# A change to a kernel

A Trainium2 kernel in raw Bass. Each change is traced through the code before it is run; then its result is given, and at the end why.

## The inputs

From the reference program:

~~~python
D_MODEL = 1024
BATCH = 1
SEQ = 256
DEPTH = 2
DEC_BATCH = 8
DEC_SEQ = 8
PAST_LEN = 2048
PAGE_SIZE = 128
SSD_HEAD_DIM = 64
SSD_WIDTH = D_MODEL
SSD_HEADS = SSD_WIDTH // SSD_HEAD_DIM
SSD_GROUPS = 2
SSD_STATE = 128
CONV_WIDTH = 4
CONV_DIM = SSD_WIDTH + 2 * SSD_GROUPS * SSD_STATE
SSD_CHUNK = 128
RET_HEADS = 4
RET_WIDTH = D_MODEL
RET_V_DIM = RET_WIDTH // RET_HEADS
RET_QK_DIM = RET_V_DIM // 2
RET_CHUNK = 128
ROPE_BASE = 10000.0
MIX_WIDTH = SSD_WIDTH + RET_WIDTH
IN_SIZES = (SSD_WIDTH, CONV_DIM, SSD_HEADS, RET_HEADS * RET_QK_DIM, RET_HEADS * RET_QK_DIM, RET_WIDTH, RET_WIDTH)
IN_DIM = SSD_WIDTH + CONV_DIM + SSD_HEADS + 2 * RET_HEADS * RET_QK_DIM + 2 * RET_WIDTH
N_MEM = 256
XA_HEADS = 4
XA_HEAD_DIM = D_MODEL // XA_HEADS
N_EGROUPS = 4
EXPERTS_PER_GROUP = 4
N_EXPERTS = N_EGROUPS * EXPERTS_PER_GROUP
TOP_K = 2
EXPERT_FF = D_MODEL // 2
RMS_EPS = 1e-6
kernel_name = 'hymba_ssd_retention_hmoe_decode_step'
~~~

The reference program's inputs, by name, type and shape:

~~~text
x_prompt: float32 [1, 256, 1024]
x_sample: float32 [8, 8, 1024]
mem_prompt: float32 [1, 256, 1024]
state_ssm: float32 [2, 8, 16, 64, 128]
state_conv: float32 [2, 8, 3, 1536]
state_ret: float32 [2, 8, 4, 128, 256]
cache_mem_k: float32 [2, 8, 256, 4, 256]
cache_mem_v: float32 [2, 8, 256, 4, 256]
norm_mix: float32 [2, 1024]
w_in: float32 [2, 1024, 5648]
conv_w: float32 [2, 4, 1536]
conv_b: float32 [2, 1536]
dt_bias: float32 [2, 16]
a_log: float32 [2, 16]
d_skip: float32 [2, 16]
ssd_gain: float32 [2, 1024]
ret_gain: float32 [2, 1024]
w_out: float32 [2, 2048, 1024]
norm_mem: float32 [2, 1024]
w_mq: float32 [2, 1024, 1024]
w_mk: float32 [2, 1024, 1024]
w_mv: float32 [2, 1024, 1024]
w_mo: float32 [2, 1024, 1024]
norm_ffn: float32 [2, 1024]
w_rg: float32 [2, 1024, 4]
b_rg: float32 [2, 4]
w_re: float32 [2, 1024, 16]
b_re: float32 [2, 16]
w_gate: float32 [2, 16, 1024, 512]
w_up: float32 [2, 16, 1024, 512]
w_down: float32 [2, 16, 512, 1024]
norm_final: float32 [1024]
~~~

## The kernel

This version passes the check below. Parts that the changes do not touch are left out, as marked.

~~~python
from contextlib import ExitStack
import numpy as np
import concourse.bass as bass
from concourse import mybir
F32 = mybir.dt.float32
ACT = mybir.ActivationFunctionType
ALU = mybir.AluOpType
AX = mybir.AxisListType
P = 128
DEPTH = 2
D = 1024
KD = D // P
SEQ = 256
DB, DS = 8, 8
NS = DB * DS
T = SEQ + NS
PAST = 2048
H, HD, G, N = 16, 64, 2, 128
CW = 4
CC = 12
RH, DK, DV = 4, 128, 256
M = 256
XH = 4
EG, EPG = 4, 4
E = 16
# ... lines 26 to 31 left out
BANK = 512
TOK0 = [0, 128, 256]
TOKN = [128, 128, 64]
SLAB = KD * P
QUAD = 4 * SLAB
RING = 3
Q_V, Q_K, Q_Q, Q_XBC, Q_DT, Q_Z, Q_G = 0, 2, 3, 4, 7, 8, 10
# ... lines 39 to 56 left out
XOUT = XW - (CW - 1)
# ... lines 58 to 69 left out
PARAMS = [("norm_mix", KD), ("norm_mem", KD), ("norm_ffn", KD), ("norm_final", KD), ("ssd_gain", KD),
          ("ret_gain", KD), ("d_skip", KD), ("conv_b", CC), ("conv_w", CC * CW), ("dt_bias", 1), ("a_log", 1),
          ("route_b", EG + E), ("route_w", KD * (EG + E))]
PAT, PN = layout_of(PARAMS)
# ... lines 74 to 82 left out
    half = DK // 2
# ... lines 84 to 98 left out
    scale = DK ** -0.5
# ... lines 100 to 114 left out
def build(nc, stream, params, consts, x_in, mem_in, y_out, st_out, conv_out, mk_out, mv_out):
    with ExitStack() as ctx:
        def sb(name, *shape):
            return ctx.enter_context(nc.sbuf_tensor(name, [P, *shape], F32))
        def sem(name):
            return ctx.enter_context(nc.semaphore(name))
        ring = sb("ring", RING, QUAD)
        cst = sb("cst", CN)
        par = sb("par", DEPTH, PN)
# ... lines 124 to 126 left out
        work = sb("work", work_n)
        states_out = sb("states_out", 2, 2048)
        rstd = sb("rstd", T)
        head_rows = sb("head_rows", 2, T)
        dt_row, acum_row = head_rows[:, 0, :], head_rows[:, 1, :]
        squares = head_rows
# ... lines 133 to 145 left out
        psum = ctx.enter_context(nc.psum_tensor("psum", [P, 8, BANK], F32))
        def view(tensor, at, *shape):
            n = int(np.prod(shape))
            v = tensor[:, at:at + n]
            if len(shape) == 1:
                return v
            names = "abcde"[:len(shape)]
            return v.rearrange(f"p ({' '.join(names)}) -> p {' '.join(names)}",
                               **{k: s for k, s in zip(names, shape)})
        zv = view(work, 0, KD, T)
# ... lines 156 to 165 left out
        b_tok = view(work, 19268, 3, G * N)
# ... lines 167 to 172 stand in the diff
        q_dec_s = hflat[:, 1280:1536].rearrange("p (h t) -> p h t", h=RH)
# ... lines 174 to 182 left out
        vt_mem = view(work, 16196, KD, M)
        v_mem = view(work, 0, 2, D)
        q_all = view(work, 2048, KD, T)
# ... lines 186 to 195 left out
        hidden = view(work, 9280, 4 * P)
# ... lines 197 to 202 stand in the diff
        gate_row = view(work, 7040, T)
# ... lines 204 to 217 left out
        sel = view(work, R0 + 220, 3, E)
        ranked = view(work, R0 + 270, 3, E)
# ... lines 220 to 222 left out
        most = view(work, R0 + 382, 1)
# ... lines 224 to 226 left out
        def k_(name, n, rows_=P, at=0):
            return cst[0:rows_, CAT[name] + at:CAT[name] + at + n]
        ident, ones = k_("ident", P), k_("ones", P)
# ... lines 230 to 234 left out
        s_acc = sem("s_acc")
# ... lines 236 to 241 stand in the diff
        s_rotated = sem("s_rotated")
# ... lines 243 to 291 left out
        s_vt = sem("s_vt")
        s_vtout = sem("s_vtout")
        s_mkstore = sem("s_mkstore")
        s_mvstore = sem("s_mvstore")
        s_q = sem("s_q")
        s_qout = sem("s_qout")
# ... lines 298 to 306 left out
        s_ottout = sem("s_ottout")
# ... lines 308 to 313 stand in the diff
        s_ht = sem("s_ht")
        s_htout = sem("s_htout")
        s_cnt = sem("s_cnt")
# ... lines 317 to 348 left out
        s_tstore = sem("s_tstore")
# ... lines 350 to 356 stand in the diff
            return ring[:, q % RING, :]
        def tok(t):
            return slice(TOK0[t], TOK0[t] + TOKN[t])
        def cols(t):
            return slice(TILE0[t], TILE0[t] + LN[t])
# ... lines 362 to 375 left out
        def _(sp):
            sp.dma_start(cst[:, 0:FIRST], consts[:, 0:FIRST]).then_inc(s_const, 16)
            sp.dma_start(x[:], x_in).then_inc(s_const, 16)
            sp.dma_start(par[:], params.rearrange("l p n -> p l n")).then_inc(s_const, 16)
# ... lines 380 to 402 left out
        def _(pe):
# ... lines 404 to 406 left out
            def first(ins):
                for sm in riding:
                    ins.then_inc(sm, 1)
                riding.clear()
                return ins
            def sums_of_squares(L, k):
                done = (L * NNORM + k) * KD
                if k == 0:
                    for j in range(KD):
                        pe.wait_ge(s_sq, done + j + 1)
                        mm = pe.matmul(psum[:, SUM_BANK[k], 0:T], ones, h[:, j, :], start=(j == 0), stop=(j == KD - 1))
                else:
                    pe.wait_ge(s_acc, (L * 2 + k) * (KD - 2))
                    pe.matmul(psum[:, SUM_BANK[k], 0:T], ones, rstd[:], start=True, stop=False)
# ... lines 421 to 430 stand in the diff
                        first(mm)
                return mm
            def transposes(outs_ins):
                for o, i in outs_ins:
                    mm = pe.transpose(o, i, ident[0:i.shape[0], 0:i.shape[0]])
                return mm
            def turned_rows(out, src, t):
                if t < 2:
                    return pe.transpose(out, src[:, cols(t)], ident)
                for j in range(4):
                    own = TILE0[t] + j * DS
                    mm = pe.matmul(out[32 * j:32 * j + DS, :], src[:, own:own + DS], ident, start=True, stop=True,
# ... lines 443 to 476 stand in the diff
                    if j == 0:
                        first(mm)
                mm.then_inc(s_proj, 1)
                n_proj += 1
# ... lines 481 to 527 left out
                def broadcast(step):
# ... lines 529 to 533 left out
                    pe.matmul(psum[:, (5, 7)[step % 2], 0:BANK], ones[0:H, :], rows[0:H, :], start=True, stop=True)\
# ... lines 535 to 541 stand in the diff
                    for _ in range(chunks):
# ... lines 543 to 547 left out
                        products(out, w, (c % 4) * SLAB, P, mem).then_inc(s_mkv, 1)
# ... lines 549 to 576 left out
                for step in range(10):
# ... lines 578 to 580 left out
                    if step < KD:
                        project(Q_G, [step], banks=2)
                        if step == KD - 1:
                            turn_late(0)
                            turn_late(1)
# ... lines 586 to 592 stand in the diff
                            pe.wait_ge(s_exp, L * 10 + 9)
# ... lines 594 to 617 left out
                for t in range(3):
# ... lines 619 to 626 left out
                    if t < 2:
                        for r in range(RH):
                            for e in range(2):
                                o = psum[:, 2 + r // 2, (r % 2) * 2 * P + e * P:(r % 2) * 2 * P + (e + 1) * P]
                                mm = pe.matmul(o, v_tok[:, t, r * DV + e * P:r * DV + (e + 1) * P],
                                               decays[:, 0, r * P:(r + 1) * P], start=True, stop=(t == 0),
                                               skip_group_check=True)
                                if t == 1:
                                    mm = pe.matmul(o, states_out[:, 0, 1024 + r * DV + e * P:1024 + r * DV + (e + 1) * P],
                                                   decays[:, 1, r * P:(r + 1) * P], start=False, stop=True,
                                                   skip_group_check=True)
# ... lines 638 to 654 left out
                def from_states(k):
# ... lines 656 to 661 left out
                    for i in range(RH if ret else G):
                        width = DV if ret else BANK
                        src = q_dec_s[:, i, :] if ret else xbc[:, 10 + i, tok(2)]
                        for j in range(4):
                            own = gb * LG + j * DS
                            a = j * 1024 + i * width
                            mm = pe.matmul(psum[32 * j:32 * j + DS, 5 + i * width // BANK,
                                                i * width % BANK:i * width % BANK + width],
                                           src[:, own:own + DS], w[:, a:a + width], start=True, stop=True,
                                           skip_group_check=True)
# ... lines 672 to 724 left out
                for r in range(RH):
                    mm = pe.matmul(psum[:, (2, 3, 5, 6)[r], 0:T], ones, h[:, 2 * r, :], start=True, stop=True)
                    if r == 0:
                        first(mm)
# ... lines 729 to 734 stand in the diff
                        pe.wait_ge(s_xadd, L * 16 + j - 3)
                    for i in range(2 * KD):
                        if j == 0 and i % KD == 0:
                            pe.wait_ge(s_mix, L * 2 + i // KD + 1)
                        a = (j % 2) * 2 * SLAB + i * P
                        src = xbc[:, i, :] if i < KD else kq[:, i - KD, :]
                        mm = pe.matmul(psum[:, j % 4, 0:T], w[:, a:a + P], src, start=(i == 0), stop=(i == 15))
                        if i == 0:
                            first(mm)
# ... lines 744 to 758 stand in the diff
                        w = quad(pe, L, Q_MQ[hp])
                        if c >= 4:
# ... lines 761 to 766 stand in the diff
                    for t in range(2):
# ... lines 768 to 795 left out
                def turn_probs(hp):
                    for i in range(XT):
                        u = 4 * hp + i
                        pe.wait_ge(s_prob, L * 8 + u + 1)
                        if hp == 0:
                            pe.wait_ge(s_qout, L * KD + 4 + i + 1)
# ... lines 802 to 856 left out
                for c in range(KD):
# ... lines 858 to 860 left out
# ... lines 861 to 898 stand in the diff
# ... lines 899 to 960 left out
                pe.wait_ge(s_htout, (L + 1) * 6)
# ... lines 962 to 997 left out
                with pe.Else():
# ... lines 999 to 1005 stand in the diff
                    mm = pe.transpose(psum[0:E, 5, TOK0[t]:TOK0[t] + TOKN[t]],
                                      spilt_gates[0:TOKN[t], t, :], ident[0:TOKN[t], 0:TOKN[t]])
# ... lines 1008 to 1034 left out
        def _(act):
            def square(L, k, j):
                if k == 0:
                    dst = h[:, j, :]
                else:
                    dst = squares[:, j % 2, :]
                    if j >= 2:
                        act.wait_ge(s_acc, (L * 2 + k - 1) * (KD - 2) + max(1, j - 2))
                act.activation(dst, x[:, j, :], ACT.Square, scale=D ** -0.5).then_inc(s_sq, 1)
                if j == KD - 2:
                    warm()
            def warm():
                act.activation(table[0:1, 0:1], k_("eps", 1, 1), ACT.Ln)
            def inverse_rms(L, k):
                act.wait_ge(s_sum, L * NNORM + k + 1)
                act.activation(rstd[:], psum[:, SUM_BANK[k], 0:T], ACT.Ln, bias=k_("eps", 1))
                act.drain()
                act.activation(rstd[:], rstd[:], ACT.Exp, scale=-0.5).then_inc(s_rstd, 1)
            def mixer(L):
                if L == 0:
# ... lines 1055 to 1061 stand in the diff
                    for _ in range(chunks):
                        c = n_mem
                        act.wait_ge(s_mkv, L * 16 + c + 1)
                        dst = k_mem[:, c, :] if c < KD else vt_mem[:, c - KD, :]
                        src = psum[:, 0, 0:M] if c < 2 else psum[:, 4, M:2 * M]
                        act.activation(dst, src, ACT.Copy).then_inc(s_mkvout, 1)
                        n_mem += 1
                nt = 0
                def evac(dst, func=ACT.Copy, rows_=P, banks=4):
                    nonlocal n_evac
                    act.wait_ge(s_proj, L * 45 + n_evac + 1)
                    act.activation(dst, psum[0:rows_, n_evac % banks, 0:T], func).then_inc(s_evac, 1)
                    n_evac += 1
                def turned(dst, width):
                    nonlocal nt
                    if nt < 12 or nt % 2 == 0:
# ... lines 1078 to 1085 stand in the diff
                    act.wait_ge(s_proj, L * 45 + n_evac + 1)
                    b = n_evac % 4
                    act.activation(raw[:, c, CW - 1:XS0], psum[:, b, 0:SEQ], ACT.Copy)
                    act.activation(raw[:, c, XS0:XW].rearrange("p (b j) -> p b j", b=DB)[:, :, CW - 1:],
                                   psum[:, b, SEQ:T].rearrange("p (b j) -> p b j", b=DB), ACT.Copy)\
                        .then_inc(s_evac, 1)
# ... lines 1092 to 1094 left out
                act.activation(dt_tmp[0:H, 2, :], dt_tmp[0:H, 1, :], ACT.Exp, scale=-1.0).then_inc(s_dta, 1)
# ... lines 1096 to 1128 left out
                def late(i):
                    act.wait_ge(s_late, L * 3 + i + 1)
                    dst, src = ((x_last[:, 0:BANK], psum[:, 2, :]), (x_last[:, BANK:], psum[:, 3, :]),
                                (b_last, psum[:, 1, 0:G * N]))[i]
                    act.activation(dst, src, ACT.Copy).then_inc(s_lateout, 1)
                for step in range(10):
                    t, i = place_of(step)
                    n = LN[t]
                    hb, banks = heads_of(t)
# ... lines 1138 to 1152 left out
                    if step == 4:
                        act.wait_ge(s_cs, L * 2 + 1)
                        act.activation(states_out[:, 0, 0:1024].rearrange("p (a b) -> p a b", a=2),
                                       psum[:, 2:4, :], ACT.Copy).then_inc(s_csout, 1)
# ... lines 1157 to 1167 left out
                for t in range(3):
# ... lines 1169 to 1177 left out
                    if t == 0:
                        act.wait_ge(s_kv, L * 2 + 1)
                        act.activation(states_out[:, 0, 1024:2048].rearrange("p (a b) -> p a b", a=2),
                                       psum[:, 0:2, :], ACT.Copy).then_inc(s_kvout, 1)
# ... lines 1182 to 1196 left out
                act.activation(h[:, :, tok(2)], xbc[:, 0:KD, tok(2)], ACT.Square, scale=DV ** -0.5).then_inc(s_sq6, 1)
# ... lines 1198 to 1200 left out
                act.activation(h[:], kq[:], ACT.Square, scale=DV ** -0.5).then_inc(s_sq6, 1)
                act.activation(rstd6[:, 0:2, :], psum[:, 0:2, 0:T], ACT.Ln, bias=k_("eps", 1))
                act.drain()
                act.activation(rstd6[:, 0:2, :], rstd6[:, 0:2, :], ACT.Exp, scale=-0.5).then_inc(s_rstd6, 1)
                memory(1)
                act.wait_ge(s_sum6, L * 2 + 2)
                for at in (2, 5):
                    o = 2 if at == 2 else 4
                    act.activation(rstd6[:, o:o + 2, :], psum[:, at:at + 2, 0:T], ACT.Ln, bias=k_("eps", 1))
                act.drain()
# ... lines 1211 to 1228 stand in the diff
                        act.wait_ge(s_xmax, L * 8 + u + 1)
                        for rr in range(2):
                            act.activation(prob[:, i, 2 * hp + rr, :], psum[:, i, rr * M:(rr + 1) * M], ACT.Exp,
                                           bias=xmax[:, u, rr:rr + 1], scale=1.0 / 16,
                                           accum_out=xsum[:, u, rr:rr + 1])
                        act.drain().then_inc(s_xexp, 1)
                def prompt_out(hp):
                    for j in range(4 * hp, 4 * hp + 4):
                        act.wait_ge(s_xo, L * KD + j + 1)
                        act.activation(h[:, j, 0:SEQ], psum[:, 4 + j % 4, 0:SEQ], ACT.Copy).then_inc(s_xoout, 1)
                def sample_out(hp):
                    for gb in range(GB):
# ... lines 1241 to 1249 stand in the diff
                sample_out(1)
                prompt_out(1)
                for j in range(KD):
                    act.wait_ge(s_xadd, L * 16 + KD + j + 1)
# ... lines 1254 to 1266 stand in the diff
                def packed(p, half):
# ... lines 1268 to 1276 left out
                for p in range(PAIRS):
# ... lines 1278 to 1288 left out
                    act.activation(y_pair[:, 0:BANK], psum[:, 2, :], ACT.Copy).then_inc(s_y0, 1)
                act.wait_ge(s_spilt, L + 1)
                with act.If(act.value_load(spilt[P - 1:P, L:L + 1], min_val=0, max_val=1) > 0):
                    act.wait_ge(d_gt, L + 1)
                    act.activation(gate_row[0:E, :], psum[0:E, 5, 0:T], ACT.Copy).then_inc(d_grow, 1)
                    for e in range(E):
                        act.wait_ge(d_gb, L * E + e + 1)
                        act.activation(all_gates[:, e, :], psum[:, 6, 0:T], ACT.Copy).then_inc(d_gbout, 1)
# ... lines 1297 to 1308 left out
            for L in range(DEPTH):
                mixer(L)
                attention(L)
                moe(L)
# ... lines 1313 to 1325 stand in the diff
                    dve.tensor_tensor(x[:, j, :], x[:, j, :], psum[:, j % 4, 0:T], ALU.add).then_inc(s_xadd, 1)
                    if j >= 2:
                        dve.wait_ge(s_sq, (L * NNORM + k) * KD + j)
# ... lines 1329 to 1336 stand in the diff
                    tmp = rot_tmp[:, j % 2, :]
                    dve.tensor_tensor(tmp, psum[:, 4 + j % 2, 0:T], k_("sin", T), ALU.mult)
                    dve.tensor_tensor(kq[:, j, :], kq[:, j, :], k_("cos", T), ALU.mult)
# ... lines 1340 to 1346 left out
                                    w[:, a:a + DB * (CW - 1)].rearrange("p (b j) -> p b j", b=DB))
# ... lines 1348 to 1354 stand in the diff
                dve.drain().then_inc(s_dtv, 1)
# ... lines 1356 to 1373 left out
                dve.drain().then_inc(s_dtv, 1)
# ... lines 1375 to 1381 stand in the diff
                    wa, ba = PAT["conv_w"] + c * CW, PAT["conv_b"] + c
                    dve.tensor_scalar(a, raw[:, c, 0:XOUT], par[:, L, wa:wa + 1], par[:, L, ba:ba + 1],
                                      ALU.mult, ALU.add)
                    for j in range(1, CW):
                        dve.drain()
                        ins = dve.scalar_tensor_tensor(out=a, in0=raw[:, c, j:j + XOUT],
                                                       scalar=par[:, L, wa + j:wa + j + 1], in1=a,
                                                       op0=ALU.mult, op1=ALU.add)
                    ins.then_inc(s_conv, 1)
# ... lines 1391 to 1399 left out
                for i, src in enumerate((dt_row, acum_row, acum_row)):
# ... lines 1401 to 1403 left out
                    ins = dve.tensor_copy(wide[0:H, i, :].rearrange("p (b m j) -> p b m j", b=DB, j=DS),
                                          a.unsqueeze(2).broadcast_to([H, DB, 32 // DS, DS]))
                ins.then_inc(s_wide, 1)
# ... lines 1407 to 1409 left out
                for i in range(12, 21):
                    if i % 2 == 1:
                        dst, t, at, width = outs[i - 12]
                        dve.wait_ge(s_t, L * 22 + i + 1)
                        dve.tensor_copy(dst[t][:, at:at + width], psum[:, 4 + i % 4, 0:width])\
# ... lines 1415 to 1421 stand in the diff
                    dve.tensor_tensor(rows[0:H, :].rearrange("p (h l) -> p h l", h=hb),
                                      acum_row[0:H, cols(t)].unsqueeze(1).broadcast_to([H, hb, n]),
                                      ident[0:H, i * hb:(i + 1) * hb].unsqueeze(2).broadcast_to([H, hb, n]), ALU.mult)\
                        .then_inc(s_rows, 1)
                def add_skip(step):
# ... lines 1427 to 1429 left out
                    for c in range(hb // 2):
                        ch = i * hb // 2 + c
                        a = PAT["d_skip"] + ch
                        ins = dve.scalar_tensor_tensor(out=xbc[:, ch, cols(t)], in0=xbc[:, ch, cols(t)],
                                                       scalar=par[:, L, a:a + 1], in1=psum[:, 6, c * n:(c + 1) * n],
                                                       op0=ALU.mult, op1=ALU.add)
                    ins.then_inc(s_yout, 1)
# ... lines 1437 to 1464 left out
                for step in range(10):
                    t, i = place_of(step)
                    n = LN[t]
                    hb, banks = heads_of(t)
# ... lines 1469 to 1472 left out
                            dve.tensor_tensor(cbm[:], cb, k_("causal", P).unsqueeze(1).broadcast_to([P, G, P]),
                                              ALU.mult)
# ... lines 1475 to 1516 left out
                    dve.tensor_tensor(xt, xt, decay_end[:].unsqueeze(2).broadcast_to([P, H, HD]), ALU.mult)\
                        .then_inc(s_xdec, 1)
                    if t == 1:
# ... lines 1520 to 1526 stand in the diff
                        dve.tensor_tensor(decays[:, 0, :], psum[:, 5, :], k_("decay", RH * P), ALU.mult)
                        if t == 1:
                            dve.tensor_tensor(decays[:, 1, :].rearrange("p (h l) -> p h l", h=RH),
                                              kq[:, RH:2 * RH, tok(t)],
# ... lines 1531 to 1580 left out
                def add_off(k):
                    ret, gb = STATES[k]
                    own = slice(SEQ + gb * LG, SEQ + (gb + 1) * LG)
                    dst = (kq[:, :, own] if ret else xbc[:, 0:KD, own]).rearrange("p c (b j) -> p c b j", b=4)
                    dve.wait_ge(s_offt, L * 4 + k + 1)
                    for a in range(2):
                        d = dst[:, 4 * a:4 * a + 4]
                        ins = dve.tensor_tensor(d, d, psum[:, 5 + a, :].rearrange("p (c b j) -> p c b j", c=4, b=4)
                                                [:, :, :, 0:DS], ALU.add)
                    ins.then_inc(s_offadd, 1)
                dve.wait_ge(s_oout, (L + 1) * 3)
                for k in range(4):
                    ret, gb = STATES[k]
                    quad(dve, L, Q_STATE[k])
                    if not ret:
                        dve.wait_ge(s_off, L * 4 + k + 1)
                        dve.tensor_tensor(off_tok.rearrange("p (g h d) -> p g h d", g=G, h=H // G),
                                          psum[:, 5:7, :].rearrange("p g (h d) -> p g h d", h=H // G),
                                          grown[:, gb, :].rearrange("p (g h) -> p g h", g=G).unsqueeze(3)
                                          .broadcast_to([P, G, H // G, HD]), ALU.mult).then_inc(s_offtok, 1)
# ... lines 1601 to 1618 left out
                for c in range(KD):
                    a = PAT["ssd_gain"] + c
                    ins = dve.scalar_tensor_tensor(out=xbc[:, c, :], in0=xbc[:, c, :], scalar=par[:, L, a:a + 1],
                                                   in1=rstd6[:, c // 4, :], op0=ALU.mult, op1=ALU.mult)
                ins.then_inc(s_mix, 1)
                dve.wait_ge(s_rstd6, L * 2 + 2)
                for c in range(KD):
                    a = PAT["ret_gain"] + c
                    dve.scalar_tensor_tensor(out=kq[:, c, :], in0=kq[:, c, :], scalar=par[:, L, a:a + 1],
                                             in1=rstd6[:, 2 + c // 2, :], op0=ALU.mult, op1=ALU.mult)
                dve.drain()
# ... lines 1630 to 1636 stand in the diff
                        dve.wait_ge(s_xs, L * 8 + u + 1)
                        dve.tensor_reduce(xmax[:, u, :], psum[:, i, :].rearrange("p (b m) -> p b m", b=2), AX.X, ALU.max)
# ... lines 1639 to 1655 left out
                def turned_out(hp):
                    for gb in range(GB):
                        dve.wait_ge(s_ott, L * 4 + 2 * hp + gb + 1)
                        dve.tensor_copy(h[:, 4 * hp:4 * hp + 4, SEQ + 32 * gb:SEQ + 32 * (gb + 1)]
# ... lines 1660 to 1667 stand in the diff
                turned_probs(1)
# ... lines 1669 to 1671 left out
            def moe(L):
                for i in range(2):
                    dve.wait_ge(s_store[i], 16 * (5 - i) * (L + 1))
# ... lines 1675 to 1683 stand in the diff
                tl = logits.rearrange("p (t q) e -> p t (q e)", t=3)
                for t in range(3):
                    n = TOKN[t]
                    dve.tensor_tensor(tl[0:n, t, :], psum[0:n, 7, t * 32:t * 32 + EG + E],
# ... lines 1688 to 1709 left out
                dve.memset(sel[NS:P, 2, :], 0.0)
                dve.drain().then_inc(s_rv, 1)
                dve.tensor_reduce(qmax, logits, AX.X, ALU.max)
                dve.drain()
# ... lines 1714 to 1721 stand in the diff
                                      k_("slots", CAP).unsqueeze(1).unsqueeze(1).broadcast_to([P, 3, 2, CAP]),
                                      ranked[:, :, 2 * p:2 * p + 2].unsqueeze(3).broadcast_to([P, 3, 2, CAP]),
# ... lines 1724 to 1758 left out
                for p in range(PAIRS):
# ... lines 1760 to 1769 left out
                    dve.wait_ge(s_down, 2 * n_p + 2)
# ... lines 1771 to 1776 stand in the diff
                        if e >= 1:
                            dve.wait_ge(d_gb, L * E + e)
                        dve.tensor_scalar(one_row[0:E, 0, :], gate_row[0:E, :], ident[0:E, e:e + 1], None,
# ... lines 1780 to 1805 left out
            for L in range(DEPTH):
# ... lines 1807 to 1813 stand in the diff
                pool.wait_ge(s_raw_free, L + 1)
# ... lines 1815 to 1823 left out
                pool.wait_ge(s_mkvout, L * 16 + 16)
# ... lines 1825 to 1831 stand in the diff
                pool.wait_ge(s_store[i], 16 * (5 - i) * DEPTH)
            pool.wait_ge(s_mkstore, 16 * DEPTH)
            pool.wait_ge(s_mvstore, 16 * DEPTH)
            pool.wait_ge(s_tstore, 16 * DEPTH)
# ... lines 1836 to 1880 left out
        both = [a.transpose(0, 2, 4, 3, 1, 5).reshape(PAIRS, -1, P, QUAD) for a in (gu, wd)]
# ... lines 1882 to 1899 left out
    ins = {
        "stream": stream.reshape(DEPTH * QUADS, P, QUAD),
        "params": params,
        "consts": constants(),
        "x_in": np.ascontiguousarray(features(tokens.T)),
        "mem_in": np.ascontiguousarray(features(f(mem_prompt)[0].T)),
# ... lines 1906 to 1916 left out
    both = np.empty((DEPTH, 1 + DB, P, 2, 1024), np.float32)
# ... lines 1918 to 1929 left out
~~~

## The check

Each version is built for the chip and then run in the instruction-level simulator with its race detector on. The run must end, and the outputs must be finite and agree with the reference within bounds. A version can fail by a data race, a semaphore race, a deadlock, NaN or inf, wrong values, a read of memory that it has not written, or a refusal by the build. The simulator fills memory that was never written with NaN and refuses most reads of bytes that still belong to an earlier tile. The race detector takes semaphore waits and drains, with what follows from them, as order. Queue order serves between TensorE's matmuls and transposes, except in the row-tile case below; on another engine it does not order a compute instruction's write after an earlier compute instruction's read, whatever the distance. It also counts as data races, when nothing orders them, two engines on one PSUM bank and 32-partition quadrant, reads included; two matmuls from different row tiles of one tiling mode into one bank and quadrant; and two Pool instructions in which different Q7 cores both read or both write the same 16 partitions, the cores being counted from each operand's start partition. A wait on an engine's compute instruction covers its earlier compute instructions. Most reads of SBUF or PSUM bytes last written under another tensor's name are refused, padding included.

## Change 1, to the kernel above

~~~diff
--- before.py
+++ after.py
@@ -167,6 +167,7 @@
         k_tok = view(work, 20036, 3, RH * DK)
         rot_tmp = view(work, 20036, 2, T)
         rstd6 = view(work, 13124, 6, T)
+        x_gained = view(work, 13124, KD, T)
         hflat = h[:].rearrange("p a b -> p (a b)")
         x_last = hflat[:, 0:D]
         b_last = hflat[:, D:D + G * N]
@@ -197,6 +198,8 @@
         hidden_t = view(work, 9792, FC, P)
         y_pair = view(work, 10304, D)
         by_quarter = view(work, 11328, T)
+        x_routed = view(work, 11648, KD, T)
+        rstd_tok = view(work, 14208, 3)
         all_gates = view(work, 0, E, T)
         all_silu = view(work, 5120, 2, T)
         all_hidden = view(work, 5760, FC, T)
@@ -236,6 +239,8 @@
         s_sum = sem("s_sum")
         s_rstd = sem("s_rstd")
         s_h = sem("s_h")
+        s_gain = sem("s_gain")
+        s_vout = sem("s_vout")
         s_proj = sem("s_proj")
         s_evac = sem("s_evac")
         s_rot = sem("s_rot")
@@ -308,6 +313,7 @@
         s_route = sem("s_route")
         s_quarter = sem("s_quarter")
         s_logit = sem("s_logit")
+        s_rtok = sem("s_rtok")
         s_rv = sem("s_rv")
         s_ra = sem("s_ra")
         s_pad = sem("s_pad")
@@ -350,7 +356,7 @@
         s_ystore = sem("s_ystore")
         block = ctx.enter_context(nc.Block())
         NNORM = 3
-        SUM_BANK = [0, 7, 7]
+        SUM_BANK = [7, 0, 7]
         gam = gammas()
         def quad(eng, L, q):
             eng.wait_ge(loaded[q % RING], 16 * (L * REVS + q // RING + 1))
@@ -421,10 +427,10 @@
                     pe.wait_ge(s_sq, done + KD)
                     mm = pe.matmul(psum[:, SUM_BANK[k], 0:T], ones, squares[:, 1, :], start=False, stop=True)
                 mm.then_inc(s_sum, 1)
-            def products(out, w, base, step, rhs, norm=None):
+            def products(out, w, base, step, rhs, gained=None):
                 for j in range(KD):
-                    if norm is not None:
-                        pe.wait_ge(s_h, norm * KD + j + 1)
+                    if gained is not None:
+                        pe.wait_ge(s_gain, gained * KD + j + 1)
                     a = base + j * step
                     mm = pe.matmul(out, w[:, a:a + P], rhs[:, j, :], start=(j == 0), stop=(j == KD - 1))
                     if j == 0:
@@ -443,34 +449,39 @@
                                    skip_group_check=True)
                 return mm
             def mixer(L):
-                if L == 0:
-                    sums_of_squares(L, 0)
                 n_proj = 0
-                def project(q0, chunks, banks=4, fresh=False):
+                def evacuated(n):
+                    if n < KD:
+                        pe.wait_ge(s_vout, L * KD + n + 1)
+                    else:
+                        pe.wait_ge(s_evac, L * 37 + n - KD + 1)
+                def project(q0, chunks, banks=4, src=h, gained=None):
                     nonlocal n_proj
                     for c in chunks:
                         w = quad(pe, L, q0 + c // 4)
                         if n_proj >= 4:
-                            pe.wait_ge(s_evac, L * 45 + n_proj + 1 - banks)
-                        products(psum[:, n_proj % banks, 0:T], w, (c % 4) * SLAB, P, h,
-                                 L * NNORM if fresh and c == 0 else None).then_inc(s_proj, 1)
+                            evacuated(n_proj - banks)
+                        products(psum[:, n_proj % banks, 0:T], w, (c % 4) * SLAB, P, src, gained).then_inc(s_proj, 1)
                         n_proj += 1
                         if c % 4 == 3:
                             free(q0 + c // 4)
-                project(Q_V, range(8), fresh=True)
+                project(Q_V, [0], src=x_gained, gained=L * NNORM)
+                sums_of_squares(L, 0)
+                project(Q_V, range(1, 8), src=x_gained)
+                pe.wait_ge(s_h, (L + 1) * KD)
                 project(Q_K, range(4))
                 project(Q_Q, range(4))
                 pe.wait_ge(s_tables, 16)
                 for j in range(12):
                     project(Q_XBC, [j])
                     if j < 2 * RH:
-                        pe.wait_ge(s_evac, L * 45 + 8 + j + 1)
+                        pe.wait_ge(s_evac, L * 37 + j + 1)
                         if j >= 2:
                             pe.wait_ge(s_rotated, L * 8 + j - 1)
                         pe.matmul(psum[:, 4 + j % 2, 0:T], k_("rot", P), kq[:, j, :], start=True, stop=True)\
                             .then_inc(s_rot, 1)
                 w = quad(pe, L, Q_DT)
-                pe.wait_ge(s_evac, L * 45 + n_proj - 3)
+                evacuated(n_proj - 4)
                 for j in range(KD):
                     mm = pe.matmul(psum[0:H, n_proj % 4, 0:T], w[:, j * H:(j + 1) * H], h[:, j, :],
                                    start=(j == 0), stop=(j == KD - 1))
@@ -535,7 +546,7 @@
                         .then_inc(s_bc, 1)
                 for i in (20, 21):
                     pe.wait_ge(s_tout[i % 2], turned_by(L, i))
-                pe.wait_ge(s_evac, L * 45 + n_proj)
+                evacuated(n_proj - 1)
                 n_mem = 0
                 def project_memory(chunks):
                     nonlocal n_mem
@@ -586,7 +597,7 @@
                     else:
                         if step == KD:
                             pe.wait_ge(s_mem, 16)
-                            pe.wait_ge(s_evac, (L + 1) * 45)
+                            pe.wait_ge(s_evac, (L + 1) * 37)
                             turn_late(2)
                         project_memory(1)
                         if step == 9:
@@ -729,6 +740,16 @@
                 mm.then_inc(s_sum6, 1)
                 project_memory(16 - n_mem)
                 pe.wait_ge(s_mkvout, (L + 1) * 16)
+                def turn_values(i):
+                    mc, half = i // 2, i % 2
+                    if i >= 2:
+                        pe.wait_ge(s_vtout, L * 4 + i - 1)
+                    for c in range(4):
+                        mm = pe.transpose(psum[:, 4 + half, c * P:(c + 1) * P],
+                                          vt_mem[:, 4 * half + c, mc * P:(mc + 1) * P], ident)
+                        if c == 0:
+                            first(mm)
+                    mm.then_inc(s_vt, 1)
                 for j in range(KD):
                     w = quad(pe, L, Q_OUT + j // 2)
                     if j >= 4:
@@ -744,15 +765,9 @@
                     mm.then_inc(s_wout, 1)
                     if j % 2 == 1:
                         free(Q_OUT + j // 2)
-                sums_of_squares(L, 1)
+                    if 2 <= j < 6:
+                        turn_values(j - 2)
             def attention(L):
-                for i in range(4):
-                    mc, half = i // 2, i % 2
-                    if i >= 2:
-                        pe.wait_ge(s_vtout, L * 4 + i - 1)
-                    mm = transposes([(psum[:, 4 + half, c * P:(c + 1) * P], vt_mem[:, 4 * half + c, mc * P:(mc + 1) * P])
-                                     for c in range(4)])
-                    mm.then_inc(s_vt, 1)
                 pe.wait_ge(s_vtout, (L + 1) * 4)
                 def queries(hp):
                     for c in range(4 * hp, 4 * hp + 4):
@@ -761,6 +776,8 @@
                             pe.wait_ge(s_qout, L * KD + c - 3)
                         products(psum[:, 4 + c % 4, 0:T], w, (c % 4) * SLAB, P, h,
                                  L * NNORM + 1 if c == 0 else None).then_inc(s_q, 1)
+                        if c == 0:
+                            sums_of_squares(L, 1)
                     free(Q_MQ[hp])
                 def scores(hp):
                     pe.wait_ge(s_qout, L * KD + 4 * hp + 4)
@@ -861,38 +878,42 @@
                     products(psum[:, c % 4, 0:T], w, (c % 4) * SLAB, P, h).then_inc(s_wout, 1)
                     if c % 4 == 3:
                         free(Q_MO + c // 4)
-                sums_of_squares(L, 2)
             def moe(L):
                 def turn_h(i):
                     t, half = i % 3, i // 3
-                    if i >= 2:
-                        pe.wait_ge(s_htout, L * 6 + i - 1)
-                    transposes([(psum[0:TOKN[t], i % 2, c * P:(c + 1) * P], h[:, 4 * half + c, tok(t)])
+                    transposes([(psum[0:TOKN[t], i, c * P:(c + 1) * P], x_routed[:, 4 * half + c, tok(t)])
                                 for c in range(4)]).then_inc(s_ht, 1)
                 for j in range(KD):
-                    pe.wait_ge(s_h, (L * NNORM + 2) * KD + j + 1)
+                    if j == KD - 1:
+                        sums_of_squares(L, 2)
+                    pe.wait_ge(s_gain, (L * NNORM + 2) * KD + j + 1)
                     a = PAT["route_w"] + j * (EG + E)
                     q = 32 * (j % 4)
-                    mm = pe.matmul(psum[q:q + EG + E, 6, 0:T], par[:, L, a:a + EG + E], h[:, j, :],
+                    mm = pe.matmul(psum[q:q + EG + E, 6, 0:T], par[:, L, a:a + EG + E], x_routed[:, j, :],
                                    start=(j < 4), stop=(j >= 4), skip_group_check=True)
                     if j == 0:
                         first(mm)
                 mm.then_inc(s_route, 1)
-                turn_h(0)
+                for i in range(4):
+                    turn_h(i)
+                pe.wait_ge(s_rstd, L * NNORM + 3)
+                for t in range(3):
+                    mm = pe.matmul(psum[0:TOKN[t], 7, 96 + t:97 + t], rstd[:, tok(t)], ident[:, 0:1],
+                                   start=True, stop=True)
+                mm.then_inc(s_rtok, 1)
                 pe.wait_ge(s_quarter, L + 1)
                 for t in range(3):
                     mm = pe.matmul(psum[0:TOKN[t], 7, t * 32:t * 32 + EG + E], by_quarter[:, tok(t)],
                                    k_("fold", EG + E), start=True, stop=True)
                 mm.then_inc(s_logit, 1)
-                for i in range(1, 5):
-                    turn_h(i)
+                turn_h(4)
+                turn_h(5)
                 pe.wait_ge(s_rv, 2 * L + 1)
-                pe.matmul(psum[:, 5, 0:3 * E], k_("causal", P), sel[:], start=True, stop=False, skip_group_check=True)
-                pe.matmul(psum[:, 5, E:3 * E], ones, sel[:, 0, :].unsqueeze(1).broadcast_to([P, 2, E]),
+                pe.matmul(psum[:, 7, 128:128 + 3 * E], k_("causal", P), sel[:], start=True, stop=False, skip_group_check=True)
+                pe.matmul(psum[:, 7, 128 + E:128 + 3 * E], ones, sel[:, 0, :].unsqueeze(1).broadcast_to([P, 2, E]),
                           start=False, stop=False, skip_group_check=True)
-                pe.matmul(psum[:, 5, 2 * E:3 * E], ones, sel[:, 1, :], start=False, stop=True, skip_group_check=True)\
-                    .then_inc(s_cnt, 1)
-                turn_h(5)
+                pe.matmul(psum[:, 7, 128 + 2 * E:128 + 3 * E], ones, sel[:, 1, :], start=False, stop=True,
+                          skip_group_check=True).then_inc(s_cnt, 1)
                 def pack(p, half):
                     n_p = L * PAIRS + p
                     if half == 0:
@@ -999,7 +1020,8 @@
                     for sm, n in ((d_gt, 1), (d_gb, E), (d_gate, E * FC), (d_up, E * FC),
                                   (d_down, E * FC * KD)):
                         pe.sem_inc(sm, n)
-                sums_of_squares(L + 1, 0)
+                if L == DEPTH - 1:
+                    sums_of_squares(L + 1, 0)
             def dense(L):
                 pe.wait_ge(d_start, L * (E + 1) + 1)
                 for t in range(3):
@@ -1055,7 +1077,7 @@
                     for j in range(KD):
                         square(L, 0, j)
                 inverse_rms(L, 0)
-                n_evac = 0
+                n_evac = KD
                 n_mem = 0
                 def memory(chunks):
                     nonlocal n_mem
@@ -1078,8 +1100,6 @@
                         act.wait_ge(s_t, L * 22 + nt + 1)
                         act.activation(dst, psum[:, 4 + nt % 4, 0:width], ACT.Copy).then_inc(s_tout[nt % 2], 1)
                     nt += 1
-                for c in range(8):
-                    evac(zv[:, c, :])
                 for c in range(8):
                     evac(kq[:, c, :])
                 for c in range(CC):
@@ -1211,18 +1231,15 @@
                 act.activation(rstd6[:, 2:6, :], rstd6[:, 2:6, :], ACT.Exp, scale=-0.5).then_inc(s_rstd6, 1)
                 memory(16 - n_mem)
                 for j in range(KD):
+                    if 2 <= j < 6:
+                        i = j - 2
+                        act.wait_ge(s_vt, L * 4 + i + 1)
+                        act.activation(v_mem[:, i // 2, (i % 2) * BANK:(i % 2 + 1) * BANK], psum[:, 4 + i % 2, :],
+                                       ACT.Copy).then_inc(s_vtout, 1)
                     act.wait_ge(s_xadd, L * 16 + j + 1)
                     square(L, 1, j)
                 inverse_rms(L, 1)
             def attention(L):
-                for i in range(4):
-                    act.wait_ge(s_vt, L * 4 + i + 1)
-                    act.activation(v_mem[:, i // 2, (i % 2) * BANK:(i % 2 + 1) * BANK], psum[:, 4 + i % 2, :],
-                                   ACT.Copy).then_inc(s_vtout, 1)
-                def queries(hp):
-                    for c in range(4 * hp, 4 * hp + 4):
-                        act.wait_ge(s_q, L * KD + c + 1)
-                        act.activation(q_all[:, c, :], psum[:, 4 + c % 4, 0:T], ACT.Copy).then_inc(s_qout, 1)
                 def exps(hp):
                     for i in range(XT):
                         u = 4 * hp + i
@@ -1241,9 +1258,7 @@
                         act.wait_ge(s_xos, L * 4 + 2 * hp + gb + 1)
                         act.activation(o_tok[:, gb, hp * BANK:(hp + 1) * BANK], psum[:, 2 * hp + gb, :], ACT.Copy)\
                             .then_inc(s_otok, 1)
-                queries(0)
                 exps(0)
-                queries(1)
                 exps(1)
                 prompt_out(0)
                 sample_out(0)
@@ -1254,13 +1269,16 @@
                     square(L, 2, j)
                 inverse_rms(L, 2)
             def moe(L):
-                act.wait_ge(s_route, L + 1)
-                act.activation(by_quarter, psum[:, 6, 0:T], ACT.Copy).then_inc(s_quarter, 1)
+                act.wait_ge(s_rtok, L + 1)
+                for t in range(3):
+                    act.activation(rstd_tok[0:TOKN[t], t:t + 1], psum[0:TOKN[t], 7, 96 + t:97 + t], ACT.Copy)
+                act.drain()
                 for i in range(6):
                     t, half = i % 3, i // 3
                     act.wait_ge(s_ht, L * 6 + i + 1)
                     act.activation(h_tok[0:TOKN[t], t, half * BANK:(half + 1) * BANK],
-                                   psum[0:TOKN[t], i % 2, :], ACT.Copy).then_inc(s_htout, 1)
+                                   psum[0:TOKN[t], i, :], ACT.Copy, scale=rstd_tok[0:TOKN[t], t:t + 1])\
+                        .then_inc(s_htout, 1)
                 act.wait_ge(s_rv, 2 * L + 2)
                 act.activation(expd, expd, ACT.Exp)
                 act.drain().then_inc(s_ra, 1)
@@ -1313,13 +1331,16 @@
             inverse_rms(DEPTH, 0)
         @block.vector
         def _(dve):
-            def normed(L, k, gain, dst=h):
-                dve.wait_ge(s_rstd, L * NNORM + k + 1)
+            def normed(L, gain):
+                dve.wait_ge(s_rstd, L * NNORM + 1)
                 for j in range(KD):
                     a = PAT[gain] + j
-                    ins = dve.scalar_tensor_tensor(out=dst[:, j, :], in0=x[:, j, :], scalar=par[:, min(L, 1), a:a + 1],
+                    ins = dve.scalar_tensor_tensor(out=h[:, j, :], in0=x[:, j, :], scalar=par[:, min(L, 1), a:a + 1],
                                                    in1=rstd[:], op0=ALU.mult, op1=ALU.mult)
                     ins.then_inc(s_h, 1)
+            def gained(L, gain, dst, j):
+                a = PAT[gain] + j
+                dve.tensor_scalar(dst[:, j, :], x[:, j, :], par[:, L, a:a + 1], None, ALU.mult).then_inc(s_gain, 1)
             def add_to_x(L, k):
                 for j in range(KD):
                     dve.wait_ge(s_wout, (L * 2 + k - 1) * KD + j + 1)
@@ -1329,8 +1350,24 @@
                         dve.drain()
                         so_far = squares[:, 0, :] if j == 2 else rstd[:]
                         dve.tensor_tensor(rstd[:], so_far, squares[:, (j - 1) % 2, :], ALU.add).then_inc(s_acc, 1)
+                    else:
+                        dve.drain()
+                    if k == 1:
+                        gained(L, "norm_mem", h, j)
+                    else:
+                        gained(L, "norm_ffn", x_routed, j)
             def mixer(L):
-                normed(L, 0, "norm_mix")
+                for j in range(KD):
+                    gained(L, "norm_mix", x_gained, j)
+                def values(c):
+                    dve.wait_ge(s_proj, L * 45 + c + 1)
+                    dve.tensor_tensor(zv[:, c, :], psum[:, c % 4, 0:T], rstd[:], ALU.mult).then_inc(s_vout, 1)
+                dve.wait_ge(s_rstd, L * NNORM + 1)
+                values(0)
+                values(1)
+                normed(L, "norm_mix")
+                for c in range(2, KD):
+                    values(c)
                 dve.wait_ge(s_tables, 16)
                 for j in range(2 * RH):
                     dve.wait_ge(s_rot, L * 8 + j + 1)
@@ -1348,7 +1385,7 @@
                 dve.wait_ge(s_proj, L * 45 + 29)
                 dve.drain().then_inc(freed[Q_DT % RING], 1)
                 d = [dt_tmp[0:H, i, :] for i in range(6)]
-                dve.wait_ge(s_evac, L * 45 + 29)
+                dve.wait_ge(s_evac, L * 37 + 21)
                 dve.tensor_scalar(d[0], d[0], par[0:H, L, PAT["dt_bias"]:PAT["dt_bias"] + 1], None, ALU.add)
                 dve.drain()
                 dve.scalar_tensor_tensor(out=d[1], in0=d[0], scalar=-1.0, in1=d[0], op0=ALU.mult, op1=ALU.max)
@@ -1375,7 +1412,7 @@
                 dve.tensor_tensor_scan(acum_row[0:H, :], k_("restart", T, H), d[1], 0.0, ALU.mult, ALU.add)\
                     .then_inc(s_dtv, 1)
                 for c in range(CC):
-                    dve.wait_ge(s_evac, L * 45 + 16 + c + 1)
+                    dve.wait_ge(s_evac, L * 37 + 8 + c + 1)
                     if c >= 2:
                         dve.wait_ge(s_silu, L * CC + c - 1)
                     a = conv_acc[:, c % 2, :]
@@ -1415,7 +1452,7 @@
                             .then_inc(s_tout[1], 1)
                 for i in (20, 21):
                     dve.wait_ge(s_tout[i % 2], turned_by(L, i))
-                dve.wait_ge(s_evac, L * 45 + 37)
+                dve.wait_ge(s_evac, L * 37 + 29)
                 def head_rows_of(step):
                     t, i = place_of(step)
                     hb, n = heads_of(t)[0], LN[t]
@@ -1520,7 +1557,7 @@
                         st = states_out[:, 0, 0:1024].rearrange("p (h d) -> p h d", h=H)
                         dve.tensor_tensor(st, st, keep[:].unsqueeze(2).broadcast_to([P, H, HD]), ALU.mult)
                 add_skip(9)
-                dve.wait_ge(s_evac, (L + 1) * 45)
+                dve.wait_ge(s_evac, (L + 1) * 37)
                 for t in range(3):
                     dve.wait_ge(s_score, L * 3 + t + 1)
                     if t < 2:
@@ -1630,7 +1667,12 @@
                 dve.tensor_tensor(kq[:], kq[:], gate[:], ALU.mult).then_inc(s_mix, 1)
                 add_to_x(L, 1)
             def attention(L):
-                normed(L, 1, "norm_mem")
+                def queries(hp):
+                    dve.wait_ge(s_rstd, L * NNORM + 2)
+                    for c in range(4 * hp, 4 * hp + 4):
+                        dve.wait_ge(s_q, L * KD + c + 1)
+                        dve.tensor_tensor(q_all[:, c, :], psum[:, 4 + c % 4, 0:T], rstd[:], ALU.mult)\
+                            .then_inc(s_qout, 1)
                 def maxima(hp):
                     for i in range(XT):
                         u = 4 * hp + i
@@ -1660,8 +1702,10 @@
                                         .rearrange("p c (b j) -> p c b j", b=4),
                                         psum[:, 2 * hp + gb, :].rearrange("p (c b j) -> p c b j", c=4, b=4)[:, :, :, 0:DS])\
                             .then_inc(s_ottout, 1)
+                queries(0)
                 maxima(0)
                 probabilities(0)
+                queries(1)
                 maxima(1)
                 turned_probs(0)
                 probabilities(1)
@@ -1675,9 +1719,11 @@
                 dve.wait_ge(s_tstore, 16 * (L + 1))
                 dve.wait_ge(s_mkstore, 16 * (L + 1))
                 dve.wait_ge(s_mvstore, 16 * (L + 1))
-                normed(L, 2, "norm_ffn")
                 dve.memset(logits[:], 0.0)
                 dve.memset(h_tok[NS:P, 2, :], 0.0).then_inc(s_pad, 1)
+                dve.wait_ge(s_route, L + 1)
+                dve.wait_ge(s_rstd, L * NNORM + 3)
+                dve.tensor_tensor(by_quarter, psum[:, 6, 0:T], rstd[:], ALU.mult).then_inc(s_quarter, 1)
                 dve.drain()
                 dve.wait_ge(s_logit, L + 1)
                 a = PAT["route_b"]
@@ -1714,8 +1760,8 @@
                 dve.tensor_tensor(expd, logits, qmax.unsqueeze(2).broadcast_to([P, NQ, EPG]), ALU.subtract)
                 dve.drain().then_inc(s_rv, 1)
                 dve.wait_ge(s_cnt, L + 1)
-                dve.tensor_tensor(ranked, sel, psum[:, 5, 0:3 * E].rearrange("p (t e) -> p t e", t=3), ALU.mult)
-                dve.tensor_reduce(most, psum[:, 5, 2 * E:3 * E], AX.X, ALU.max)
+                dve.tensor_tensor(ranked, sel, psum[:, 7, 128:128 + 3 * E].rearrange("p (t e) -> p t e", t=3), ALU.mult)
+                dve.tensor_reduce(most, psum[:, 7, 128 + 2 * E:128 + 3 * E], AX.X, ALU.max)
                 dve.drain()
                 def choose(p):
                     dve.tensor_tensor(chosen[:, p].rearrange("p t (a c) -> p t a c", a=2),
@@ -1771,6 +1817,8 @@
                     dve.tensor_copy(y_pair[:, BANK:], psum[:, 3, :]).then_inc(s_y1, 1)
                 added(PAIRS - 1)
                 with dve.If(dve.value_load(spilt[P - 1:P, L:L + 1], min_val=0, max_val=1) > 0):
+                    for j in range(KD):
+                        dve.tensor_tensor(h[:, j, :], x_routed[:, j, :], rstd[:], ALU.mult)
                     dve.drain().then_inc(d_start, 1)
                     dve.wait_ge(d_grow, L + 1)
                     for e in range(E):
@@ -1807,7 +1855,7 @@
                 mixer(L)
                 attention(L)
                 moe(L)
-            normed(DEPTH, 0, "norm_final")
+            normed(DEPTH, "norm_final")
         @block.gpsimd
         def _(pool):
             for L in range(DEPTH):
@@ -1825,7 +1873,7 @@
                 pool.dma_start(mv_out[L], vt_mem[:]).then_inc(s_mvstore, 16)
             for i in range(2):
                 c = slice(i * KD // 2, (i + 1) * KD // 2)
-                pool.wait_ge(s_h, DEPTH * NNORM * KD + (i + 1) * KD // 2)
+                pool.wait_ge(s_h, DEPTH * KD + (i + 1) * KD // 2)
                 pool.dma_start(y_out[:, c, :], h[:, c, :]).then_inc(s_ystore, 16)
             pool.wait_ge(s_ystore, 32)
             for i in range(2):
~~~

### Trace

1. Hunks, in order.
- Views: `x_gained` at work 13124..15684, `x_routed` 11648..14208, `rstd_tok` 14208..14211.
- Semaphores `s_gain`, `s_vout`, `s_rtok`; `SUM_BANK` becomes `[7, 0, 7]`.
- `products` waits on `s_gain`. V projects from `x_gained`, with the sums after chunk 0. `s_evac` drops to 37 per layer.
- The value turns move into the out-projection, banks 4 and 5.
- Sums 1 go after query chunk 0, bank 0. Sums 2 go inside the routing loop, bank 7.
- moe PE: turns go to banks 0..5, new `s_rtok` matmuls go to bank 7 columns 96..98, and counts move from bank 5 to bank 7 column 128.
- ACT loses V, query and by_quarter evacuations, gains `rstd_tok`, and scales `h_tok`.
- DVE gains `gained`, `values`, `queries`, by_quarter and a dense rebuild of `h`. Pool's `s_h` target becomes `DEPTH * KD`.

2. Counts of `s_gain`. The mixer gives 8 and each `add_to_x` gives 8, so 24 a layer, which is `NNORM * KD`. Waits are L*24+j+1, then L*24+8+j+1, then L*24+16+j+1. All agree. `s_h` gets 8 a layer from `normed`; PE waits (L+1)*8, and Pool waits 16+4 and 16+8 with the final 8. Agrees.

3. Counts of `s_evac`. 8+12+1+8+8 = 37. At the dt projection `n_proj` = 28, so `evacuated(24)` waits L*37+17, and the old value 25 less 8 is 17. DVE's 29 becomes 21 and 37 becomes 29. ACT starts at `n_evac = KD`, so its `s_proj` targets and `n_evac % 4` keep their values. Q_V chunk 4 waits `s_vout` 1 before reusing bank 0. These close.

4. Does the mixer deadlock at its head? PE does chunk 0 after `s_gain` 8, then sums, then chunks 1..3, then waits for `s_vout` 1. ACT makes rstd from the sums; DVE does `values(0)`, `values(1)`, `normed`, then values 2..7. PE reaches chunk 5 on `s_vout` 2 and goes on at 3 after `normed`. No cycle.

5. Is bank 7 free at `sums_of_squares(L, 0)`, and held long enough? ACT reads it after `s_sum`. PE goes past `s_h` (L+1)*8 only after `normed`, which waits `s_rstd`. The transposes into banks 4..7 come later on the queue. The line `pe.wait_ge(s_h, (L + 1) * KD)` closes the second half, that the bank is held long enough.

6. Does `x_gained` or `gained` at a mixer's head read `x` in order? For L=0 the old first DVE wait in the mixer was `s_rstd`; now `gained` reads `x` and `par` with no printed wait on `s_const`. For L=1 it follows the last add to `x` without a printed drain. Lines 1780 to 1805 precede the loop and are left out, so this stays open and is not guessed at.

7. Value turns. At j=2 PE turns into bank 4 and ACT waits `s_vt` 1 before its square 2. PE at j=4 waits `s_xadd` 1 and `s_vtout` 1; at j=5 `s_xadd` 2 and `s_vtout` 2. ACT at j=3 has already done square 2, which needs `s_acc` 1, which DVE gives at j=2 after two squares. At j=5 ACT waits `s_vt` 4, issued after output 5. No cycle.

`v_mem` (0..2048) overlays `zv`. The turns follow output 2, and output 0 waited for both `s_mix` counts, hence the printed gating. No printed reader of `zv` remains there.

8. `gained` into `h` for k=1. PE's last printed read of `h` before it is the group-norm sums, covered by `s_sum6`, `s_rstd6` and DVE's wait on the latter. Bank 0 for sums 1: PE has passed `s_gain` L*24+16, after all DVE reads of banks 0..3. Scores then wait `s_qout`, and DVE's `queries` wait `s_rstd` L*3+2. Closed.

9. `gained` into `x_routed` for k=2 runs before DVE's waits on `s_store`, `s_tstore`, `s_mkstore`, `s_mvstore`. Whether any of those transfers still reads 11648..14208 depends on Pool and SP lines left out. Where R0 and `h_tok` lie is also left out. Open.

10. moe PE, banks 0..5. Turns 0..3 write banks 0..3 after `s_gain` (L*3+2)*8+8, which follows DVE's additions from those banks. Turns 4 and 5 write banks 4 and 5 whose printed attention reads fed the out-projection. Sums 2 write bank 7; ACT reads it for Ln, and PE waits `s_rstd` L*3+3 before its next bank 7 write. That much is ordered.

11. The new bank 7 traffic. PE writes
`psum[0:TOKN[t], 7, 96 + t:97 + t]` and increments `s_rtok`. ACT waits `s_rtok` L+1 and then reads `psum[0:TOKN[t], 7, 96 + t:97 + t]` three times into `rstd_tok`. What holds PE off bank 7 during those reads?

PE's next instructions are `pe.wait_ge(s_quarter, L + 1)` and three matmuls into `psum[0:TOKN[t], 7, t * 32:t * 32 + EG + E]`. Formerly ACT incremented `s_quarter`. Now DVE does: `dve.wait_ge(s_route, L + 1)`, `dve.wait_ge(s_rstd, L * NNORM + 3)`, then the product into `by_quarter`. `s_rstd` came from ACT before its `rstd_tok` reads, and `s_route` from PE. Neither carries those reads.

So, for L=0: `s_quarter` can reach 1 while ACT is still in its t=0 copy. PE writes partitions 0..127 of bank 7 at columns 0..19 while ACT reads partitions 0..127 of bank 7 at column 96. Columns differ, but the Trainium skill's PSUM page says guarding must go by bank and quadrant, since the hardware neither arbitrates nor stalls and disjoint columns still collide.

12. Could another wait order them? The wait on `s_htout` comes much later on PE (`(L + 1) * 6`). Turns 4 and 5 carry no wait now, the old `s_htout` waits having been removed. `s_rv` comes from DVE after `s_logit`; ACT's `drain` increments nothing. The reverse order, logits after the reads, has no edge. DVE's read of `psum[0:n, 7, ...]` after `s_logit` is likewise unordered with ACT's reads, and the count matmuls at column 128 too. The fault follows from printed lines on every schedule, since no edge exists.

13. Remaining places. The `rstd_tok` matmul gives rstd per token since `ident[:, 0:1]` picks partition 0 of `rstd`. The scale operand [n, 1] is legal for ACT, and `act.drain()` precedes its use. Dense `h` is rebuilt before `d_start` with a drain. The last sums run only for L=1; for L=0 the next mixer does them. No value fault appears.

14. Weighing. Steps 6 and 9 rest on unseen lines and would also be data races. Step 11 is closed by no line: ACT's reads of bank 7 against PE's logit matmuls. The forecast is a data race on PSUM bank 7 in the first layer's routing.

Verdict before the run: it fails with a data race (chance of passing: 4 in 100).

### Result

The version failed with a data race.

~~~text
PsumBankConflict: PSUM bank conflict (core 0): Activation READ(psum) and the earlier PE WRITE(psum) both use PSUM bank 7, partitions 0-31, and nothing orders them: the earlier instruction is PE instruction #1585 and engine Activation is only synchronized with PE instructions through #1583.
Prior Instruction I-2594 :  PE Matmult out=[dt.float32@psum_set+3616:[[4096, 128], [1, 20]]] in=[dt.float32@cst_set+2905:[[2925, 128], [1, 20]], dt.float32@work_set+11456:[[21572, 128], [1, 128]]] start_tensor_calc=True stop_tensor_calc=True tile_size=(128, 128) tile_position=(0, 0) 
Current Instruction I-7042 : ACT Activation wait:S[s_rtok]>=1 out=[dt.float32@work_set+14208:[[21572, 128], [1, 1]]] in=[dt.float32@psum_set+3680:[[4096, 128], [1, 1]], 0, 1, 0] func=ActivationFunctionType.Copy 
~~~

## Trying a fix

Steps 11 and 12 found this fault: ACT's `rstd_tok` copy (I-7042, bank 7 column 96) meets PE's first logit matmul (I-2594, #1585), while `s_rtok` covers PE only through #1583. Moving the `by_quarter` product to DVE removed ACT from `s_quarter`; PE needs a completion from ACT's three copies.

~~~diff
--- before.py
+++ after.py
@@ -315,4 +315,5 @@
         s_logit = sem("s_logit")
         s_rtok = sem("s_rtok")
+        s_rtokout = sem("s_rtokout")
         s_rv = sem("s_rv")
         s_ra = sem("s_ra")
@@ -903,4 +904,5 @@
                 mm.then_inc(s_rtok, 1)
                 pe.wait_ge(s_quarter, L + 1)
+                pe.wait_ge(s_rtokout, L + 1)
                 for t in range(3):
                     mm = pe.matmul(psum[0:TOKN[t], 7, t * 32:t * 32 + EG + E], by_quarter[:, tok(t)],
@@ -1273,5 +1275,5 @@
                 for t in range(3):
                     act.activation(rstd_tok[0:TOKN[t], t:t + 1], psum[0:TOKN[t], 7, 96 + t:97 + t], ACT.Copy)
-                act.drain()
+                act.drain().then_inc(s_rtokout, 1)
                 for i in range(6):
                     t, half = i % 3, i // 3
~~~

The drain signals once a layer, after all three bank 7 reads, so the target L + 1 is met. PE holds its logits until then; DVE's logit reads and the count matmuls follow. ACT needs only `s_rtok`, issued before PE's wait, so no cycle arises. The open risks lie later: the add at the end of layer 0 before `gained` reads `x`, and the final sums moved from bank 0 to bank 7 beside readers not printed. Chance of passing: 70 in 100.

The patched version failed with a data race.

~~~text
PsumBankConflict: PSUM bank conflict (core 0): PE WRITE(psum) and the earlier DVE READ(psum) both use PSUM bank 7, partitions 0-31, and nothing orders them: the earlier instruction is DVE instruction #1086 and engine PE is only synchronized with DVE instructions through #1084. Two engines may not access one 2048-byte PSUM bank within the same 32-partition quadrant at the same time, reads included and whether or not their bytes overlap (here partitions 0-127 on DVE and 0-127 on PE): the bank is one single-ported RAM per partition and the hardware does not arbitrate. On trn2 the NEFF runs to completion and NRT reports TRAINIUM_NC_ERROR_TYPE_PSUM_COLLISION (NRT_EXEC_COMPLETED_WITH_ERR, code 1004), a colliding read can return corrupted data and a colliding Activation or DVE write is mostly dropped; measured for every pairing of a PE write, an Activation read or write and a DVE read or write in one block, clean across quadrants and across banks. Order the two with a semaphore wait, or put them on different banks. (neuron-cc's scheduler fences such pairs, in a pass concourse does not run; 
~~~

### A second try, on top of the first

The first fault is gone; one that it hid now shows, and the message is cut before its instruction lines. DVE #1086 read bank 7, while PE's write there knows DVE only through #1084. Likely the write is the last `sums_of_squares(L + 1, 0)` and the read an expert addition to `x`, whose lines are left out. `SUM_BANK = [7, 0, 7]` moved those sums from bank 0. For `k == 0` the first matmul's own wait is for square 0, so the last addition may still be reading bank 7. The mixer's call is held by all eight `s_gain` counts after layer 0's additions; the final call has no such hold. A repair that keeps bank 7 must have every addition that reads it ordered before the first write. Square j reads the finished `x[:, j, :]`, so all eight squares supply that without another bank.

~~~diff
--- before.py
+++ after.py
@@ -1024,4 +1024,5 @@
                         pe.sem_inc(sm, n)
                 if L == DEPTH - 1:
+                    pe.wait_ge(s_sq, (L + 1) * NNORM * KD + KD)
                     sums_of_squares(L + 1, 0)
             def dense(L):
~~~

The target is 2 * 24 + 8 = 56, the count that the last matmul of those sums already awaits, so no new total is asked for. Squares with `k == 0` write `h` and await no sum, so no cycle is seen. ACT's square 7 needs the last addition, which puts every DVE read of bank 7 before PE's write. The risk is that the cut message means another bank 7 pair, such as the counts, or that a later fault remains. Chance of passing: 80 in 100.

The patched version passed the check.

The pass confirms both waits together; the patched version was not run on a chip. They cure both conflicts. The second gives up the overlap of the last sums with squares 1 to 7; the original's bank 0 for that call, in `inverse_rms` too, is another place to mend. That additions read bank 7, and that square 7 follows them all, rests on left-out lines. Try 1's "first logit matmul" is the second, t=1: 3616 = 7·512+32.

## Why change 1 failed

The rule that decides the first fault, in the Trainium skill's PSUM page and in the check, goes by bank and 32-partition quadrant, not by columns. Before change 1, ACT raised `s_quarter`, and the `rstd_tok` copies did not exist, so no ACT read of bank 7 stood beside the logit matmuls.

The runs bear out a second fault under the same rule: DVE's reads of a bank and quadrant must be ordered before a later PE write there. The per-square wait in `sums_of_squares` protects each operand in `h`, not the bank. Until change 1 the final call wrote bank 0. That the reads were the expert additions is likely, since their lines are left out; the passing run agrees with it.

A run on a chip would go wrong if such a pair overlaps: the PSUM page measured a TensorE write against a ScalarE or a VectorE read of one bank and quadrant raising `PSUM_COLLISION`, with mostly wrong data for colliding readers. This kernel's own timing on a chip was not run.

The trace in hindsight. The forecast was right about the first fault. Step 11 decided it, and step 12 rightly excluded `s_htout` and `s_rv` as cover. The recounts hold: 37 evacuations, 24 gains a layer, 17 at the dt projection.

The trace missed the second fault. Step 5 asked whether bank 7 is free for the sums in the mixers, and step 13 noted that the last sums run only for L=1, but no step asked who reads bank 7 before that final call.

Steps 6 and 9 rested on left-out lines. The patched version keeps the early `gained` reads and the placement of `x_routed`, and it passed, so the check found no race in either.

Step 12 also named DVE's bank 7 logit read and the count matmuls as unordered with ACT's copies. The patched version orders them too: PE waits for those copies before the logit matmuls, and both the DVE read and the count matmuls follow.

To carry over. When a change moves a semaphore's increment from one engine to another, or puts a result in another PSUM bank already in use, go through every call that uses the bank, the last one included: list every engine that reads or writes that bank and quadrant, and find what orders each two accesses from different engines, reads against reads included. Disjoint columns do not help, and a wait for a matmul's operand need not cover its bank.
